# A change to a kernel

A Trainium2 kernel in raw Bass. Each change is traced through the code before it is run; then its result is given, and at the end why.

## The inputs

From the reference program:

~~~python
D_MODEL = 1024
BATCH = 1
SEQ = 512
DEPTH = 1
GRID_W = 64
CTX_LEN = 256
EPS = 1e-6
ROPE_BASE = 10000.0
Q_BLOCK = 128
N_MOD = 6
S5_WIDTH = D_MODEL // 4
S5_GROUP = 16
S5_GROUPS = S5_WIDTH // S5_GROUP
S5_STATE = 64
S5_DT_MIN = 0.001
S5_DT_MAX = 0.1
DIFF_HEADS = 4
DIFF_HEAD_DIM = 64
DIFF_V_DIM = 2 * DIFF_HEAD_DIM
DIFF_QK_WIDTH = DIFF_HEADS * 2 * DIFF_HEAD_DIM
DIFF_WIDTH = DIFF_HEADS * DIFF_V_DIM
DIFF_SCALE = DIFF_HEAD_DIM ** -0.5
MLA_HEADS = 4
MLA_Q_RANK = D_MODEL // 4
MLA_KV_RANK = D_MODEL // 8
MLA_NOPE = 64
MLA_ROPE = 32
MLA_V = 64
MLA_WIDTH = MLA_HEADS * MLA_V
MLA_SCALE = (MLA_NOPE + MLA_ROPE) ** -0.5
MIX_WIDTH = S5_WIDTH + DIFF_WIDTH + MLA_WIDTH
IN_SIZES = (S5_WIDTH, DIFF_QK_WIDTH, DIFF_QK_WIDTH, DIFF_WIDTH, MLA_Q_RANK, MLA_KV_RANK, MLA_ROPE)
IN_WIDTH = sum(IN_SIZES)
MOE_GROUPS = 4
MOE_PER_GROUP = 8
MOE_EXPERTS = MOE_GROUPS * MOE_PER_GROUP
MOE_TOP_K = 2
MOE_HIDDEN = D_MODEL // 2
kernel_name = "hybrid_s5_diffattn_mla_hmoe_dit"
~~~

The reference program's inputs, by name, type and shape:

~~~text
x: float32 [1, 512, 1024]
c: float32 [1, 1024]
ctx: float32 [1, 256, 1024]
c_ctx: float32 [1024]
w_mod: float32 [1, 1024, 6144]
b_mod: float32 [1, 6144]
norm_mix_g: float32 [1, 1024]
norm_ffn_g: float32 [1, 1024]
w_in: float32 [1, 1024, 2208]
s5_a_re: float32 [1, 2, 16, 64]
s5_a_im: float32 [1, 2, 16, 64]
s5_log_step: float32 [1, 2, 16]
s5_b_re: float32 [1, 2, 16, 64, 16]
s5_b_im: float32 [1, 2, 16, 64, 16]
s5_c_re: float32 [1, 2, 16, 16, 64]
s5_c_im: float32 [1, 2, 16, 16, 64]
s5_d: float32 [1, 256]
s5_w_glu: float32 [1, 256, 256]
s5_b_glu: float32 [1, 256]
diff_lambda: float32 [1, 4, 64]
diff_subln_g: float32 [1, 128]
mla_q_norm_g: float32 [1, 256]
mla_w_uq: float32 [1, 256, 384]
mla_kv_norm_g: float32 [1, 128]
mla_w_ukv: float32 [1, 128, 512]
w_out: float32 [1, 1024, 1024]
moe_w_group: float32 [1, 1024, 4]
moe_b_group: float32 [1, 4]
moe_w_router: float32 [1, 1024, 32]
moe_b_router: float32 [1, 32]
moe_w1: float32 [1, 32, 1024, 512]
moe_w3: float32 [1, 32, 1024, 512]
moe_w2: float32 [1, 32, 512, 1024]
final_norm_g: float32 [1024]
~~~

## The kernel

This version passes the check below. Parts that the changes do not touch are left out, as marked.

~~~python
import math
from contextlib import ExitStack
import concourse.bass as bass
from concourse import mybir
F32 = mybir.dt.float32
I32 = mybir.dt.int32
ALU = mybir.AluOpType
ACT = mybir.ActivationFunctionType
AX = mybir.AxisListType
P = 128
D = 1024
KD = D // P
LAT, CTX = 512, 256
TOK = CTX + LAT
NT, NCT = TOK // P, CTX // P
NLT = LAT // P
# ... lines 17 to 19 left out
S5W, GRP, NG, NS = 256, 16, 16, 64
NPAIR = NG // 2
CH = 8
NCH = TOK // CH
NCC = CTX // CH
NCL = LAT // CH
NPOW = CH + 1
# ... lines 27 to 30 left out
QRANK, KVRANK = 256, 128
DSCALE = DHD ** -0.5
MSCALE = MQ ** -0.5
LAM_INIT = 0.8 - 0.6 * math.exp(-0.3 * 0)
NE, EPG, NGR = 32, 8, 4
TOPK = 2
NBLK = NE + (LAT * TOPK - NE) // P
# ... lines 38 to 42 left out
R_SD, R_BGLU, R_QN, R_KVN, R_SUB, R_ARE, R_AIM, NROW = 80, 82, 84, 86, 87, 88, 104, 120
M_SH, M_SC, M_G, F_SH, F_SC, F_G = range(6)
# ... lines 45 to 48 left out
    ins = [("in", Z_Q - S5W, S5W), ("in", Z_Q, 512), ("in", Z_K, 512), ("in", Z_V, 512), ("in", Z_M, Z_ALL - Z_M)]
    return mod(0) + ins + mod(1) + mod(2) + [("out", 0), ("out", 1)]
def build(nc, a, out):
    ctx = ExitStack()
    sems = {}
    def sem(name):
        if name not in sems:
            sems[name] = ctx.enter_context(nc.semaphore(name))
        return sems[name]
# ... lines 58 to 64 left out
        def settle(self):
            self.eng.wait_ge(self.sem, self.n)
    with ctx:
        def sb(name, shape, dt=F32):
            return ctx.enter_context(nc.sbuf_tensor(name, shape, dt))
        RING = 3
        W = sb("W", [P, RING, 4096])
        HTR = sb("HTR", [P, 6144])
        QKV = sb("QKV", [P, 8192])
        MP = sb("MP", [P, 7168])
        S5R = sb("S5R", [P, 9984])
        ZR = sb("ZR", [P, 1984])
        CST = sb("CST", [P, 3 * P])
        ident, ones, tri = CST[:, 0:P], CST[:, P:2 * P], CST[:, 2 * P:3 * P]
# ... lines 79 to 83 left out
        modc = sb("modc", [P, 48, 2])
        gmc = sb("gmc", [P, KD, 2])
        gfc = sb("gfc", [P, KD])
# ... lines 87 to 104 left out
        QR = sb("QR", [P, 2, 512])
        io_i = sb("io_i", [P, NBLK], I32)
# ... lines 107 to 117 stand in the diff
            return PS[:, 512 * b + off:512 * b + off + n]
        hT = HTR[:, :].rearrange("p (k t) -> p k t", k=KD)
# ... lines 120 to 134 left out
        UT = S5R[:, 0:1536].rearrange("p (h j c) -> p h j c", h=2, j=CH)
        UU = S5R[:, 1536:3072].rearrange("p (g c) -> p g c", g=NG)
        yacc = S5R[:, 3072:4096].rearrange("p (g c) -> p g c", g=NG)
        CL = S5R[:, 4096:6400].rearrange("p (r q k n) -> p r q k n", r=2, q=NPAIR, k=NPOW)
        PBT = S5R[:, 6400:8448].rearrange("p (r q s) -> p r q s", r=2, q=NPAIR)
        TPL = S5R[:, 6400:8448].rearrange("p (g m) -> p g m", g=NG)
# ... lines 141 to 149 left out
        HH = MP[:, X0 + 3072:X0 + 3072 + 2 * NPAIR * (NCH + 1)].rearrange("p (r q c) -> p r q c", r=2, q=NPAIR)
# ... lines 151 to 159 left out
        GF = QKV[:, 4096:5120]
# ... lines 161 to 164 left out
        hg = S5R[:, 2048:3072]
        hgT = S5R[:, 3072:4096].rearrange("p (k s) -> p k s", k=KD)
# ... lines 167 to 173 stand in the diff
        mask = rt[:, 144:272].rearrange("p (t e) -> p t e", t=NLT)
        oneh = rt[:, 272:528].rearrange("p (k t e) -> p k t e", k=TOPK, t=NLT)
        emsk = rt[:, 528:656].rearrange("p (t e) -> p t e", t=NLT)
# ... lines 177 to 185 stand in the diff
        junk = rt[:, 2304:3328]
        junk2 = HTR[:, 4096:5120]
# ... lines 188 to 193 stand in the diff
        u_d = dram("u_d", [2 * P, CH, NCH])
        k_d = dram("k_d", [2, 2 * GRP, NPAIR, KW])
# ... lines 196 to 215 stand in the diff
        zi = {w: n for n, w in enumerate(ztiles)}
        turns = [w for w in ztiles if w[0] in ("q", "k", "m", "uq", "ukv")]
# ... lines 218 to 233 left out
        for g, b0 in ((1, 1), (2, 10)):
# ... lines 235 to 240 left out
        def used(n):
            what = plan[n]
            if what[0] == "out":
                return sem("op"), 2 * NLT
            if what[0] == "in":
                kind = "uqkvm"[[Z_Q - S5W, Z_Q, Z_K, Z_V, Z_M].index(what[1])]
                return sem("z"), max(i for w, i in zi.items() if w[0] == kind) + 1
            return sem("mod_used"), KD // 2 * what[1] + what[2] + 1
        block = ctx.enter_context(nc.Block())
        @block.sync
        def _(sp):
# ... lines 252 to 256 left out
            for n, what in enumerate(plan):
# ... lines 258 to 267 left out
                if what[0] == "mod":
                    _, g, r = what
                    src = a["w_mod"][0][2 * P * r:2 * P * (r + 1), 2048 * g:2048 * (g + 1)]
                    sp.dma_start(mslot(n), src.rearrange("(k p) n -> p k n", p=P)).then_inc(sem(f"ring_in{n % RING}"), 16)
# ... lines 272 to 275 left out
                    src = a["w_out"][0][:, 512 * what[1]:512 * (what[1] + 1)]
                sp.dma_start(wslot(n, src.shape[1]), src.rearrange("(k p) n -> p k n", p=P)).then_inc(
# ... lines 278 to 306 stand in the diff
                    sp.dma_start(yk_of[t][:, k, :], pair_d[k * LAT + t * P:k * LAT + (t + 1) * P, :]).then_inc(
                        sem(f"tile_in{t}"), 16)
            for t in range(NLT):
                sp.wait_ge(*((sem("fin"), t + 1) if t < 2 else (sem("fin_v"), t - 1)))
                sp.dma_start(out[0, t * P:(t + 1) * P, :], XN[:, t, :]).then_inc(sem("out_done"), 16)
            sp.wait_ge(sem("out_done"), 16 * NLT)
        @block.gpsimd
        def _(pool):
# ... lines 315 to 321 left out
                               pattern=[[-1, P]], channel_multiplier=1).then_inc(sem("ident"), 1)
# ... lines 323 to 339 left out
            st(pool.iota(io_i[:, :], pattern=[[1, NBLK]], base=0, channel_multiplier=0))
            for k in range(TOPK):
# ... lines 342 to 347 stand in the diff
            pool.memset(S5R[0:2 * GRP, 4096:4096 + 7 * NPAIR * GRP], 0.0).then_inc(sem("kz"), 1)
# ... lines 349 to 356 left out
            for r, name in enumerate(("s5_c_re", "s5_c_im")):
                for twice in range(2):
                    small(cn[:, 4 * r:4 * r + 4, NS * twice:NS * (twice + 1)],
# ... lines 360 to 365 stand in the diff
            small(wukv[:, :], a["mla_w_ukv"][0], "small_in")
# ... lines 367 to 371 left out
            for h in range(2):
                pool.dma_start(u_d[h * P:(h + 1) * P], UT[:, h]).then_inc(sem("u_out"), 16)
# ... lines 374 to 388 left out
            pool.wait_ge(sem("yacc"), 4)
            yv = y_d.rearrange("(g n) j c -> j n g c", n=GRP)
            for j in range(CH):
                pool.dma_start(yv[j], yacc[GRP * j:GRP * (j + 1)]).then_inc(sem("y_out"), 16)
# ... lines 393 to 398 stand in the diff
            pool.wait_ge(sem("xh_out"), 16 * NLT)
            pool.wait_ge(sem("xhf_tr"), NLT)
            pool.memset(hg, 0.0).then_inc(sem("hg_clear"), 1)
            pool.wait_ge(sem("slots_clear"), 16)
            for k in range(TOPK):
                pool.wait_ge(sem("pos_k"), k + 1)
                for t in range(NLT):
                    pool.indirect_dma_start(slot_d, bass.IndirectOffsetOnAxis(pos_k[:, k, t:t + 1], 0),
                                            pair_i[:, k, t, :], None, bounds_check=NBLK * P - 1,
                                            oob_is_err=False).then_inc(sem("slot_out"), 16)
            pool.wait_ge(sem("slot_out"), 16 * TOPK * NLT)
            pool.dma_start(slots[:, :, :], slot_d.rearrange("(r b) c -> r b c", r=P)).then_inc(sem("slot_in"), 16)
# ... lines 411 to 417 stand in the diff
                if not isinstance(count, int):
                    cell = cells.setdefault(sm.name, len(cells) + 1)
                    pool.tensor_tensor(held[:, cell:cell + 1], held[:, 0:1], held[:, 0:1], ALU.add)
            def entry(b, c):
                return slots[:, b:b + 1, c] if isinstance(b, int) else slots[:, bass.ds(b, 1), c]
            def gather(b):
                pool.tensor_copy(gidx[:, :], entry(b, 0)).then_inc(sem("gidx"), 1)
# ... lines 425 to 451 stand in the diff
                pool.wait_ge(sem("normed"), t + 1)
                pool.tensor_tensor(XN[:, t, :], XN[:, t, :], fng, ALU.mult).then_inc(sem("fin"), 1)
        @block.tensor
        def _(pe):
            mm, tr = pe.matmul, pe.transpose
            pe.wait_ge(sem("ident"), 1)
            pe.wait_ge(sem("c_in"), 32)
            tr(bank(1, R_BMOD), rows[0:R_BMOD, :], ident[0:R_BMOD, 0:R_BMOD]).then_inc(sem("c_t"), 1)
# ... lines 460 to 469 left out
                ins.then_inc(sem("mod_used"), 1)
# ... lines 471 to 478 left out
                    pe.wait_ge(sem("hT_a"), t - 2)
                    pe.wait_ge(sem("hT_d"), t - 2)
# ... lines 481 to 486 left out
            tr(bank(0, NROW), rows[0:NROW, :], ident[0:NROW, 0:NROW]).then_inc(sem("cols_t"), 1)
            pe.wait_ge(sem("lsb"), 1)
            tr(bank(7, 16), lsb[:, :, :].rearrange("p g s -> p (g s)"), ident[0:16, 0:16]).then_inc(sem("ls_t"), 1)
# ... lines 490 to 493 left out
            mod_rows(0, 3, 6)
# ... lines 495 to 502 stand in the diff
                    pe.wait_ge(sem("z_free"), n - 3)
# ... lines 504 to 512 stand in the diff
                ins.then_inc(sem("z"), 1)
# ... lines 514 to 517 left out
            pe.wait_ge(sem("bc"), 1)
# ... lines 519 to 558 left out
                    pe.wait_ge(sem("yacc"), 2)
# ... lines 560 to 593 left out
            def s5_outputs(d):
# ... lines 595 to 611 stand in the diff
            for t in range(NCT, NT):
# ... lines 613 to 635 left out
            pe.wait_ge(sem("yacc"), 4)
# ... lines 637 to 756 left out
            pe.wait_ge(sem("mask"), 1)
            for t in range(NLT):
# ... lines 759 to 831 stand in the diff
            def small(dst, src, name):
# ... lines 833 to 854 left out
                act.wait_ge(sem("mod_used"), KD // 2 * (g + 1))
# ... lines 856 to 878 left out
                ins.then_inc(sem("hT_a"), 1)
# ... lines 880 to 994 left out
            act.wait_ge(sem("gfc"), 1)
            for t in range(NLT):
                act.wait_ge(sem("xn"), 2 * t + 2)
                root_ms(XN[:, t, :], D, sml[:, 32 + t:33 + t], "xn_ms", junk2)
                if t >= 1:
                    for t2 in ([t - 1] if t < NLT - 1 else [t - 1, t]):
                        act.wait_ge(sem("xhf_tr"), t2 + 1)
                        for k in range(4):
                            ins = A(hfT[:, k, t2 * P:(t2 + 1) * P], bank(4 + 2 * (t2 % 2), P, k * P), ACT.Identity,
                                    scale=gfc[:, k:k + 1], bias=modc[:, 8 * F_SH + k, 0:1])
                        ins.then_inc(sem("hfT_a"), 1)
            act.wait_ge(sem("g_in"), 1)
            A(gra, gra, ACT.Exp).then_inc(sem("g_exp"), 1)
# ... lines 1008 to 1041 stand in the diff
            for t in range(NLT):
                act.wait_ge(sem("x_out"), t + 1)
# ... lines 1044 to 1047 left out
        def _(dve):
            V = nc.vector
            st = Chain(dve, "dve_steps")
            tt, ts, stt, cp = V.tensor_tensor, V.tensor_scalar, V.scalar_tensor_tensor, V.tensor_copy
            def bc(ap, n, axis):
                x = ap.unsqueeze(axis)
                shape = list(x.shape)
                shape[axis] = n
                return x.to_broadcast(shape)
# ... lines 1057 to 1127 left out
            dve.wait_ge(sem("modc"), 1)
# ... lines 1129 to 1133 left out
            for t in range(NT):
# ... lines 1135 to 1139 left out
                ins.then_inc(sem("hT_d"), 1)
            dve.wait_ge(sem("ct_t"), 1)
            ctv = PS[:, 3072:4096].rearrange("p (i q g n) -> p i q g n", i=8, q=4, g=2)
            for g2 in range(2):
                s = slice(NS * g2, NS * g2 + NS)
                for i in range(8):
                    r, d, hf = i // 4, i // 2 % 2, i % 2
                    ins = cp(BC[s, 2 + r, NPAIR * d + 4 * hf:NPAIR * d + 4 * hf + 4, :], ctv[s, i, :, g2, :])
# ... lines 1148 to 1157 stand in the diff
            def s5_setup(d, between=lambda i: None):
                q0 = NPAIR * d
# ... lines 1160 to 1234 left out
                    dve.wait_ge(sem("bc"), 1)
# ... lines 1236 to 1281 left out
                    dve.wait_ge(sem("yy"), 2 * d + h + 1)
# ... lines 1283 to 1285 left out
                        cp(dst, src).then_inc(sem("yacc"), 1)
                    else:
                        tt(dst, src, dst, ALU.add).then_inc(sem("yacc"), 1)
# ... lines 1289 to 1433 left out
                            ALU.mult).then_inc(sem("gfc"), 1)
# ... lines 1435 to 1470 left out
            dve.wait_ge(sem("gfc"), 1)
# ... lines 1472 to 1484 left out
            st(ts(tri_inc[0:NE, :], ident[0:NE, 0:NE], 1.0, None, ALU.mult))
# ... lines 1486 to 1491 stand in the diff
            st.settle()
# ... lines 1493 to 1522 left out
            first_max(oneh[:, 1], emsk, NE, wts[:, 6, :], ra)
# ... lines 1524 to 1535 stand in the diff
            st(ts(wts[:, 2, :], wts[:, 4, :], 1.0, None, ALU.add))
# ... lines 1537 to 1539 left out
            st(V.reciprocal(wts[:, 0, :], wts[:, 3, :]))
# ... lines 1541 to 1554 stand in the diff
                st(ts(blk, pos, -(P - 1) / 2.0, 1.0 / P, ALU.add, ALU.mult))
                st(ts(pos, pos, float(NBLK), None, ALU.mult))
                st.settle()
                st(ts(blk, blk, MAGIC, MAGIC, ALU.add, ALU.subtract))
# ... lines 1559 to 1598 stand in the diff
            for t in range(NLT):
                dve.wait_ge(sem(f"tile_in{t}"), 16 + 16 * TOPK)
# ... lines 1601 to 1603 left out
                stt(XN[:, t, :], y1, wts[:, 1, t:t + 1], XN[:, t, :], ALU.mult, ALU.add).then_inc(sem("x_out"), 1)
# ... lines 1605 to 1631 left out
~~~

## The check

Each version is built for the chip and then run in the instruction-level simulator with its race detector on. The run must end, and the outputs must be finite and agree with the reference within bounds. A version can fail by a data race, a semaphore race, a deadlock, NaN or inf, wrong values, a read of memory that it has not written, or a refusal by the build. The simulator fills memory that was never written with NaN and refuses most reads of bytes that still belong to an earlier tile.

## Change 1, to the kernel above

~~~diff
--- before.py
+++ after.py
@@ -107,11 +107,10 @@
         io_f = sb("io_f", [P, NBLK])
         pair_i = sb("pair_i", [P, TOPK, NLT, 2], I32)
         slots = sb("slots", [P, NBLK, 2], I32)
-        btab = sb("btab", [1, NBLK + 1], I32)
+        btab = sb("btab", [1, NBLK + 2], I32)
         pos_k = sb("pos_k", [P, TOPK, NLT], I32)
         gidx = sb("gidx", [P, 1], I32)
         sidx = sb("sidx", [P, 1], I32)
-        sidx_last = sb("sidx_last", [P, 1], I32)
         held = sb("held", [1, 8])
         PS = ctx.enter_context(nc.psum_tensor("PS", [P, 4096], F32))
         def bank(b, n=512, off=0):
@@ -167,7 +166,6 @@
         hid = S5R[:, 4096:4608]
         hidT = S5R[:, 4608:5120].rearrange("p (k s) -> p k s", k=4)
         ysb = S5R[:, 5120:6144]
-        ysb_last = S5R[:, 6656:7680]
         sg = S5R[:, 6144:6656]
         rt = S5R[:, 6656:9984]
         logit = rt[:, 0:144].rearrange("p (t e) -> p t e", t=NLT)
@@ -177,9 +175,13 @@
         ra = rt[:, 656:784].rearrange("p (t e) -> p t e", t=NLT)
         rb = rt[:, 784:912].rearrange("p (t e) -> p t e", t=NLT)
         tri_inc, tri128 = rt[:, 1000:1032], rt[:, 1032:1064]
-        nb_b, nbv, endv = rt[:, 1064:1192], rt[:, 1192:1193], rt[:, 1193:1194]
-        nbt = rt[:, 1194:1198]
-        cmpb = rt[:, 1200:1200 + NBLK + 1]
+        fb_b, hb_b = rt[:, 1064:1192], rt[:, 1320:1448]
+        fhv, endv = rt[:, 1192:1194], rt[:, 1194:1196]
+        nbt, left = rt[:, 1196:1200], rt[:, 1448:1449]
+        cmpf, cmph = rt[:, 1456:1456 + NBLK], rt[:, 1200:1200 + NBLK + 2]
+        triI128, rest128 = rt[:, 1504:1536], rt[:, 1536:1568]
+        tdb = rt[:, 1576:1640]
+        wexp, nful = rt[:, 1568:1569], rt[:, 1569:1570]
         goh = rt[:, 1260:1276].rearrange("p (t g) -> p t g", t=NLT)
         gra = rt[:, 1276:1292].rearrange("p (t g) -> p t g", t=NLT)
         gidxf = rt[:, 1292:1308].rearrange("p (t g) -> p t g", t=NLT)
@@ -188,6 +190,7 @@
         rp = MP[:, 5648:6672].rearrange("p (i n) -> p i n", i=4)
         jk = MP[:, 6672:6928]
         wts = sb("wts", [P, 8, NLT])
+        fcp = sb("fcp", [P, 2, KD])
         yk_of = [buf[:, 2048 * i:2048 * i + 2048].rearrange("p (k d) -> p k d", k=TOPK) for buf in (MP, HTR) for i in range(2)]
         def dram(name, shape, dt=F32):
             return nc.dram_tensor(name, shape, dt).ap()
@@ -196,20 +199,20 @@
         y_d = dram("y_d", [2 * P, CH, NCL])
         xh_d = dram("xh_d", [LAT, D])
         slot_d = dram("slot_d", [NBLK * P, 2], I32)
-        pair_d = dram("pair_d", [TOPK * LAT, D])
+        pair_d = dram("pair_d", [TOPK * LAT + 1, D])
+        perm_d = dram("perm_d", [2, D])
         plan = stream_plan()
         NL = len(plan)
         at = {what: n for n, what in enumerate(plan)}
-        W1S, W3S, W2S = NL % RING, (NL + 1) % RING, (NL + 2) % RING
-        w1s = W[:, W1S, :].rearrange("p (k h) -> p k h", k=KD)
-        w3s = W[:, W3S, :].rearrange("p (k h) -> p k h", k=KD)
-        w2s = W[:, W2S, :].rearrange("p (k d) -> p k d", k=4)
-        w2_last = W[:, W1S, :].rearrange("p (k d) -> p k d", k=4)
+        KH = KD // 2
+        w13 = W[:, 0:2, :].rearrange("p m (k h) -> p m k h", k=KD)
+        w2s = W[:, 2, :].rearrange("p (k d) -> p k d", k=4)
         def wslot(n, width=512):
             return W[:, n % RING, 0:KD * width].rearrange("p (k n) -> p k n", k=KD)
         def mslot(n):
             return W[:, n % RING, :].rearrange("p (k n) -> p k n", k=2)
-        ztiles = [("u", h) for h in range(4)]
+        U_ORDER = (0, 2, 1, 3)
+        ztiles = [("u", h) for h in U_ORDER]
         ztiles += [("q", t) for t in range(NCT, NT)] + [("k", t) for t in range(NT)]
         ztiles += [("v", t) for t in range(NT)] + [("m", t) for t in range(NT)]
         ztiles += [("uq", t) for t in range(NCT, NT)] + [("ukv", t) for t in range(NT)]
@@ -278,29 +281,48 @@
                     sem(f"ring_in{n % RING}"), 16)
             sp.wait_ge(sem("b6"), six_n[("o", DH - 1)] + 1)
             sp.dma_start(fng, a["final_norm_g"].partition_broadcast(P)).then_inc(sem("fng_in"), 16)
+            def load13(e, m, piece):
+                src = a["moe_w1" if m == 0 else "moe_w3"][0]
+                src = src[e:e + 1] if isinstance(e, int) else src[bass.ds(e, 1)]
+                src = src.rearrange("e (p k) n -> p (e k) n", k=KD)[:, KH * piece:KH * (piece + 1), :]
+                sp.dma_start(w13[:, m, KH * piece:KH * (piece + 1), :], src).then_inc(sem(f"w13_in{piece}"), 16)
+            def load2(e):
+                src = a["moe_w2"][0]
+                src = src[e:e + 1] if isinstance(e, int) else src[bass.ds(e, 1)]
+                sp.dma_start(w2s, src.rearrange("e (p k) n -> p (e k) n", k=4)).then_inc(sem("w2_in"), 16)
+            slot_free = [NL - 1 - (NL - 1 - m) % RING for m in range(RING)]
+            sp.wait_ge(*used(slot_free[1]))
+            load13(0, 1, 0)
+            load13(0, 1, 1)
+            sp.wait_ge(*used(slot_free[0]))
+            load13(0, 0, 0)
+            load13(0, 0, 1)
+            sp.wait_ge(*used(slot_free[2]))
+            load2(0)
             sp.wait_ge(sem("routed"), 1)
-            last2 = sp.value_load(btab[0:1, NBLK:NBLK + 1], min_val=LAT * TOPK // P - 2, max_val=NBLK - 2)
-            def load(dst, name, b, used, loaded, count):
-                e = sp.value_load(btab[0:1, b:b + 1] if isinstance(b, int) else btab[0:1, bass.ds(b, 1)],
-                                  min_val=0, max_val=NE - 1)
-                if used is not None:
-                    sp.wait_ge(sem(used), count)
-                src = a[name][0][bass.ds(e, 1)].rearrange("e (k p) n -> p (e k) n", p=P)
-                sp.dma_start(dst, src).then_inc(sem(loaded), 16)
-            sp.wait_ge(*used(NL - 3))
-            load(w1s, "moe_w1", 0, None, "w1_in", 0)
-            sp.wait_ge(*used(NL - 2))
-            sp.wait_ge(sem("hg_in"), 16)
-            load(w3s, "moe_w3", 0, None, "w3_in", 0)
-            sp.wait_ge(*used(NL - 1))
-            load(w2s, "moe_w2", 0, None, "w2_in", 0)
-            load(w1s, "moe_w1", 1, "w1_used", "w1_in", 1)
-            load(w3s, "moe_w3", 1, "w3_used", "w3_in", 1)
-            with sp.Fori(2, last2 + 2) as b:
-                load(w1s, "moe_w1", b, "w1_used", "w1_in", b)
-                load(w3s, "moe_w3", b, "w3_used", "w3_in", b)
-                load(w2s, "moe_w2", b - 1, "w2_used", "w2_in", b - 1)
-            load(w2_last, "moe_w2", last2 + 1, "w1_used", "w2_last", last2 + 2)
+            nful = sp.value_load(btab[0:1, NBLK:NBLK + 1], min_val=0, max_val=NBLK - 5) + 2
+            nblk = sp.value_load(btab[0:1, NBLK + 1:NBLK + 2], min_val=0, max_val=NBLK - 5) + 5
+            def expert(b):
+                return sp.value_load(btab[0:1, b:b + 1] if isinstance(b, int) else btab[0:1, bass.ds(b, 1)],
+                                     min_val=0, max_val=NE - 1)
+            def next13(b):
+                e = expert(b)
+                for piece in range(2):
+                    sp.wait_ge(sem("w13_used"), 2 * b + piece - 1)
+                    for m in range(2):
+                        load13(e, m, piece)
+            def next2(b):
+                e = expert(b)
+                sp.wait_ge(sem("w2_used"), b)
+                load2(e)
+            next13(1)
+            with sp.Fori(2, nful + 1) as b:
+                next13(b)
+                next2(b - 1)
+            next2(nful)
+            with sp.Fori(nful + 1, nblk) as b:
+                next13(b)
+                next2(b)
             sp.wait_ge(sem("moe_done"), 1)
             for t in range(NLT):
                 for k in range(TOPK):
@@ -342,6 +364,9 @@
                 st(pool.iota(pair_i[:, k, :, 0], pattern=[[P, NLT]], base=0, channel_multiplier=1))
                 st(pool.iota(pair_i[:, k, :, 1], pattern=[[P, NLT]], base=k * LAT, channel_multiplier=1))
             st(pool.memset(slots[:, :, :], SLOT_NONE))
+            st.settle()
+            st(pool.memset(slots[0:1, :, 0], 0))
+            st(pool.memset(slots[0:1, :, 1], TOPK * LAT))
             st.settle()
             pool.memset(epsb[:, :], EPS).then_inc(sem("consts"), 1)
             pool.dma_start(slot_d.rearrange("(r b) c -> r b c", r=P), slots[:, :, :]).then_inc(sem("slots_clear"), 16)
@@ -360,6 +385,7 @@
                           a[name][0].rearrange("d (h g) n p -> (g n) (d h) p", h=2), "cn_in")
             for r, name in enumerate(("s5_b_re", "s5_b_im")):
                 small(BC[:, r], a[name][0].rearrange("d (q g) p n -> (g p) (d q) n", g=2), "b_in")
+            pool.wait_ge(sem("mod_used"), KD // 2)
             small(GM[:, :], a["b_mod"][0][M_G * D:(M_G + 1) * D].partition_broadcast(P), "gm_in")
             small(wglu[:, :, :], a["s5_w_glu"][0].rearrange("(k p) n -> p k n", p=P), "small_in")
             small(wuq[:, :, :], a["mla_w_uq"][0].rearrange("(k p) n -> p k n", p=P), "small_in")
@@ -393,6 +419,13 @@
             pool.wait_ge(sem("y_out"), 16 * CH)
             for h in range(2):
                 pool.dma_start(YT[:, h], y_d[h * P:(h + 1) * P]).then_inc(sem("y_in"), 16)
+            pool.wait_ge(sem("gfc"), 1)
+            with nc.allow_non_contiguous_dma(reason="two columns of 1024"):
+                pool.dma_start(perm_d[0].rearrange("(k p) -> p k", p=P), gfc[:, :]).then_inc(sem("perm_out"), 16)
+                pool.dma_start(perm_d[1].rearrange("(k p) -> p k", p=P), modc[:, 8 * F_SH:8 * F_SH + KD, 0]).then_inc(
+                    sem("perm_out"), 16)
+            pool.wait_ge(sem("perm_out"), 32)
+            pool.dma_start(fcp[:, :, :], perm_d.rearrange("r (p k) -> p r k", p=P)).then_inc(sem("perm_in"), 16)
             for t in range(NLT):
                 pool.wait_ge(sem("xhf"), t + 1)
                 pool.dma_start(xh_d[t * P:(t + 1) * P, :], xhf[:, t, :]).then_inc(sem("xh_out"), 16)
@@ -411,7 +444,7 @@
             pool.wait_ge(sem("slot_in"), 16)
             pool.wait_ge(sem("routed"), 1)
             pool.wait_ge(sem("hg_clear"), 1)
-            last2 = pool.value_load(btab[0:1, NBLK:NBLK + 1], min_val=LAT * TOPK // P - 2, max_val=NBLK - 2)
+            nblk = pool.value_load(btab[0:1, NBLK + 1:NBLK + 2], min_val=0, max_val=NBLK - 5) + 5
             cells = {}
             def hold(sm, count):
                 pool.wait_ge(sm, count)
@@ -425,27 +458,27 @@
                 hold(sem("gidx"), b + 1)
                 pool.indirect_dma_start(hg, None, xh_d, bass.IndirectOffsetOnAxis(gidx[:, 0:1], 0),
                                         bounds_check=LAT - 1, oob_is_err=False).then_inc(sem("hg_in"), 16)
-            def scatter(b, ysb=ysb, sidx=sidx, last=False):
-                if not isinstance(b, int) and not last:
+            def scatter(b):
+                if not isinstance(b, int):
                     hold(sem("y_sc"), 16 * b)
                 pool.tensor_copy(sidx[:, :], entry(b, 1)).then_inc(sem("sidx"), 1)
                 hold(sem("sidx"), b + 1)
                 hold(sem("ysb"), 2 * b + 2)
                 pool.indirect_dma_start(pair_d, bass.IndirectOffsetOnAxis(sidx[:, 0:1], 0), ysb, None,
-                                        bounds_check=TOPK * LAT - 1, oob_is_err=False).then_inc(sem("y_sc"), 16)
+                                        bounds_check=TOPK * LAT, oob_is_err=False).then_inc(sem("y_sc"), 16)
             gather(0)
             hold(sem("hg_tr"), 1)
             gather(1)
             hold(sem("hg_tr"), 2)
             gather(2)
             scatter(0)
-            with pool.Fori(1, last2) as b:
+            with pool.Fori(1, nblk - 2) as b:
                 hold(sem("hg_tr"), b + 2)
                 gather(b + 2)
                 scatter(b)
-            scatter(last2)
-            scatter(last2 + 1, ysb_last, sidx_last, True)
-            hold(sem("y_sc"), 16 * (last2 + 2))
+            scatter(nblk - 2)
+            scatter(nblk - 1)
+            hold(sem("y_sc"), 16 * nblk)
             pool.memset(gidx[:, :], 0).then_inc(sem("moe_done"), 1)
             pool.wait_ge(sem("fng_in"), 16)
             for t in range(2):
@@ -495,8 +528,6 @@
             turn_mod(0, 7)
             for t in range(3, NT):
                 turn_tokens(t)
-            pe.wait_ge(sem("hT_a"), NT)
-            pe.wait_ge(sem("hT_d"), NT)
             def z_bank(w):
                 n = zi[w]
                 if n >= 4:
@@ -504,9 +535,11 @@
                 return bank(n % 4)
             n = at[("in", 0, S5W)]
             ring_wait(n)
-            for h in range(4):
+            for h in U_ORDER:
                 dst = z_bank(("u", h))
                 t0, nt = (0, 512) if h % 2 == 0 else (512, 256)
+                pe.wait_ge(sem("hT_a"), (t0 + nt) // P)
+                pe.wait_ge(sem("hT_d"), (t0 + nt) // P)
                 for k in range(KD):
                     ins = mm(dst[:, 0:nt], wslot(n, S5W)[:, k, (h // 2) * P:(h // 2 + 1) * P], hT[:, k, t0:t0 + nt],
                              start=(k == 0), stop=(k == KD - 1))
@@ -595,17 +628,20 @@
                 pe.wait_ge(sem("t_in"), 16 * CH * (d + 1))
                 pe.wait_ge(sem("hh"), d + 1)
                 k0, c0 = (1, NCC - 1) if d == 0 else (0, NCC + 1)
-                for g2 in range(2):
-                    if d == 1:
-                        pe.wait_ge(sem("yacc"), 2)
-                    s = slice(NS * g2, NS * g2 + NS)
+                if d == 1:
+                    pe.wait_ge(sem("yacc"), 2)
+                for q in range(NPAIR):
+                    for g2 in range(2):
+                        mm(bank(7 - g2, NCL, q * NCL), TPL[:, 2 * q + g2, :], UU[:, 2 * q + g2, NCC:NCH], start=(q == 0),
+                           stop=False, skip_group_check=True)
+                for r in range(2):
                     for q in range(NPAIR):
-                        dst = bank(7 - g2, NCL, q * NCL)
-                        mm(dst, TPL[:, 2 * q + g2, :], UU[:, 2 * q + g2, NCC:NCH], start=True, stop=False)
-                        for r in range(2):
-                            ins = mm(dst, CL[s, r, q, k0:k0 + CH, :].rearrange("p k n -> p (k n)"),
-                                     HH[s, r, q, c0:c0 + NCL], start=False, stop=(r == 1))
-                    ins.then_inc(sem("yy"), 1)
+                        for g2 in range(2):
+                            s = slice(NS * g2, NS * g2 + NS)
+                            ins = mm(bank(7 - g2, NCL, q * NCL), CL[s, r, q, k0:k0 + CH, :].rearrange("p k n -> p (k n)"),
+                                     HH[s, r, q, c0:c0 + NCL], start=False, stop=(r == 1), skip_group_check=True)
+                            if r == 1 and q == NPAIR - 1:
+                                ins.then_inc(sem("yy"), 1)
             for t in range(NCT, NT):
                 project("q", t)
             s5_kernel(0)
@@ -759,73 +795,92 @@
                 ins = mm(PS[0:NE, 2560:2561], mask[:, t, :], ones[:, 0:1], start=(t == 0), stop=(t == NLT - 1))
             ins.then_inc(sem("cnt"), 1)
             pe.wait_ge(sem("nb"), 1)
-            mm(PS[0:NE, 2562:2563], tri_inc[0:NE, :], nbv[0:NE, 0:1], start=True, stop=True).then_inc(sem("ends"), 1)
+            ends = PS[0:NE, 2562:2564]
+            mm(ends, tri_inc[0:NE, :], fhv[0:NE, :], start=True, stop=False)
+            mm(ends[:, 1:2], ones[0:NE, 0:NE], fhv[0:NE, 0:1], start=False, stop=True).then_inc(sem("ends"), 1)
             for t in range(NLT):
                 dst = bank(6, NE, t * NE)
-                mm(dst, nb_b[0:NE, :], tri128[0:NE, :], start=True, stop=False)
+                mm(dst, fb_b[0:NE, :], tri128[0:NE, :], start=True, stop=False)
                 for t2 in range(t):
                     mm(dst, ones, mask[:, t2, :], start=False, stop=False)
-                ins = mm(dst, tri, mask[:, t, :], start=False, stop=True)
-            ins.then_inc(sem("place"), 1)
+                mm(dst, tri, mask[:, t, :], start=False, stop=True)
+            mm(bank(6, NE, 128), fb_b[0:NE, :], triI128[0:NE, :], start=True, stop=True)
+            mm(bank(6, NE, 160), fb_b[0:NE, :], rest128[0:NE, :], start=True, stop=False)
+            mm(bank(6, NE, 160), hb_b[0:NE, :], tri128[0:NE, :], start=False, stop=True).then_inc(sem("place"), 1)
             pe.wait_ge(sem("cmp"), 1)
-            mm(PS[0:1, 3584:3584 + NBLK + 1], ones[0:NE, 0:1], cmpb[0:NE, :], start=True, stop=True).then_inc(sem("bt"), 1)
+            mm(PS[0:1, 3584:3584 + NBLK + 2], ones[0:NE, 0:1], cmph[0:NE, :], start=True, stop=False)
+            mm(PS[0:1, 3584:3584 + NBLK], wexp[0:NE, :], cmpf[0:NE, :], start=False, stop=True).then_inc(sem("bt"), 1)
             pe.wait_ge(sem("routed"), 1)
-            last2 = pe.value_load(btab[0:1, NBLK:NBLK + 1], min_val=LAT * TOPK // P - 2, max_val=NBLK - 2)
+            nful = pe.value_load(btab[0:1, NBLK:NBLK + 1], min_val=0, max_val=NBLK - 5) + 2
+            nblk = pe.value_load(btab[0:1, NBLK + 1:NBLK + 2], min_val=0, max_val=NBLK - 5) + 5
             def turn_rows(b):
                 pe.wait_ge(sem("hg_in"), 16 * b + 16)
                 if not isinstance(b, int) or b >= 1:
                     pe.wait_ge(sem("hgT_a"), b)
                     pe.wait_ge(sem("hgT_d"), b)
                 for k in range(KD):
-                    ins = tr(bank(k // 4, P, (k % 4) * P), hg[:, k * P:(k + 1) * P], ident)
+                    ins = tr(bank(k // 4, P, (k % 4) * P), hg.rearrange("p (q k) -> p k q", k=KD)[:, k, :], ident)
                 ins.then_inc(sem("hg_tr"), 1)
-            def up(b):
+            def up(b, half):
                 pe.wait_ge(sem("hgT_a"), b + 1)
                 pe.wait_ge(sem("hgT_d"), b + 1)
                 if not isinstance(b, int) or b >= 1:
                     pe.wait_ge(sem("hid"), b)
-                pe.wait_ge(sem("w1_in"), 16 * b + 16)
-                for k in range(KD):
-                    ins = mm(bank(2), hgT[:, k, :], w1s[:, k, :], start=(k == 0), stop=(k == KD - 1))
-                ins.then_inc(sem("w1_used"), 1)
-                pe.wait_ge(sem("w3_in"), 16 * b + 16)
-                for k in range(KD):
-                    ins = mm(bank(3), hgT[:, k, :], w3s[:, k, :], start=(k == 0), stop=(k == KD - 1))
-                ins.then_inc(sem("w3_used"), 1)
-            def turn_hid(b):
+                for piece in range(2):
+                    pe.wait_ge(sem(f"w13_in{piece}"), 32 * b + 32)
+                    for k in range(KH * piece, KH * (piece + 1)):
+                        for m in range(2):
+                            if half:
+                                r = slice(64 * m, 64 * m + 64)
+                                four = w13[:, :, k, :].rearrange("p w (q f) -> p w f q", f=4)
+                                ins = mm(PS[r, 1024:1536].rearrange("p (w f q) -> p w f q", w=2, f=2), hgT[:, k, 0:64],
+                                         four[:, :, 2 * m:2 * m + 2, :], start=(k == 0), stop=(k == KD - 1))
+                            else:
+                                ins = mm(bank(2 + m), hgT[:, k, :], w13[:, m, k, :], start=(k == 0), stop=(k == KD - 1))
+                    ins.then_inc(sem("w13_used"), 1)
+            def turn_hid(b, half):
                 pe.wait_ge(sem("hid"), b + 1)
-                for k in range(4):
-                    ins = tr(bank(4, P, k * P), hid[:, k * P:(k + 1) * P], ident)
+                for k in range(2 if half else 4):
+                    cols_k = hid[:, k * P:(k + 1) * P] if half else hid.rearrange("p (q f) -> p f q", f=4)[:, k, :]
+                    ins = tr(bank(4, P, k * P), cols_k, ident)
                 ins.then_inc(sem("hid_t"), 1)
-            def down(b, w2s=w2s, b0=5, last=False):
+            def down(b, half):
                 pe.wait_ge(sem("hidT"), b + 1)
-                if last:
-                    pe.wait_ge(sem("w2_last"), 16)
+                pe.wait_ge(sem("w2_in"), 16 * b + 16)
+                if not isinstance(b, int) or b >= 1:
+                    pe.wait_ge(sem("ysb"), 2 * b)
+                if half:
+                    for k in range(4):
+                        for n in range(2):
+                            ins = mm(PS[64 * n:64 * n + 64, 2560:3072], hidT[:, k % 2, 64 * (k // 2):64 * (k // 2) + 64],
+                                     w2s[:, k, 512 * n:512 * (n + 1)], start=(k == 0), stop=(k == 3))
                 else:
-                    pe.wait_ge(sem("w2_in"), 16 * b + 16)
-                    if not isinstance(b, int) or b >= 1:
-                        pe.wait_ge(sem("ysb"), 2 * b)
-                for n in range(2):
-                    for k in range(4):
-                        ins = mm(bank(b0 + n), hidT[:, k, :], w2s[:, k, 512 * n:512 * (n + 1)], start=(k == 0), stop=(k == 3))
+                    for n in range(2):
+                        for k in range(4):
+                            ins = mm(bank(5 + n), hidT[:, k, :], w2s[:, k, 512 * n:512 * (n + 1)], start=(k == 0), stop=(k == 3))
                 ins.then_inc(sem("w2_used"), 1)
             turn_rows(0)
-            up(0)
+            up(0, False)
             turn_rows(1)
-            turn_hid(0)
-            up(1)
-            turn_rows(2)
-            down(0)
-            turn_hid(1)
-            with pe.Fori(2, last2 + 1) as b:
-                up(b)
+            turn_hid(0, False)
+            with pe.Fori(1, nful) as b:
+                up(b, False)
                 turn_rows(b + 1)
-                down(b - 1)
-                turn_hid(b)
-            up(last2 + 1)
-            down(last2)
-            turn_hid(last2 + 1)
-            down(last2 + 1, w2_last, 0, True)
+                down(b - 1, False)
+                turn_hid(b, False)
+            up(nful, True)
+            turn_rows(nful + 1)
+            down(nful - 1, False)
+            turn_hid(nful, True)
+            down(nful, True)
+            with pe.Fori(nful + 1, nblk - 1) as b:
+                up(b, True)
+                turn_rows(b + 1)
+                turn_hid(b, True)
+                down(b, True)
+            up(nblk - 1, True)
+            turn_hid(nblk - 1, True)
+            down(nblk - 1, True)
         @block.scalar
         def _(act):
             A = nc.scalar.activation
@@ -1008,34 +1063,40 @@
             act.wait_ge(sem("e_in"), 1)
             A(wts[:, 4, :], wts[:, 4, :], ACT.Exp).then_inc(sem("e_exp"), 1)
             act.wait_ge(sem("routed"), 1)
-            last2 = act.value_load(btab[0:1, NBLK:NBLK + 1], min_val=LAT * TOPK // P - 2, max_val=NBLK - 2)
+            act.wait_ge(sem("perm_in"), 16)
+            nful = act.value_load(btab[0:1, NBLK:NBLK + 1], min_val=0, max_val=NBLK - 5) + 2
+            nblk = act.value_load(btab[0:1, NBLK + 1:NBLK + 2], min_val=0, max_val=NBLK - 5) + 5
             def rows_T(b):
                 act.wait_ge(sem("hg_tr"), b + 1)
                 for k in range(4):
-                    ins = A(hgT[:, k, :], bank(0, P, k * P), ACT.Identity, scale=gfc[:, k:k + 1],
-                            bias=modc[:, 8 * F_SH + k, 0:1])
+                    ins = A(hgT[:, k, :], bank(0, P, k * P), ACT.Identity, scale=fcp[:, 0, k:k + 1], bias=fcp[:, 1, k:k + 1])
                 ins.then_inc(sem("hgT_a"), 1)
-            def silu(b):
-                act.wait_ge(sem("w1_used"), b + 1)
+            def silu(b, half):
+                n = 256 if half else 512
+                act.wait_ge(sem("w13_used"), 2 * b + 2)
                 if not isinstance(b, int) or b >= 1:
                     act.wait_ge(sem("hid"), b)
-                A(sg, bank(2), ACT.Silu).then_inc(sem("sg"), 1)
-            def hidden_T(b):
+                A(sg[:, 0:n], bank(2, n), ACT.Silu).then_inc(sem("sg"), 1)
+            def hidden_T(b, half):
+                n = 2 if half else 4
                 act.wait_ge(sem("hid_t"), b + 1)
-                A(hidT.rearrange("p k s -> p (k s)"), bank(4), ACT.Copy).then_inc(sem("hidT"), 1)
+                if not isinstance(b, int) or b >= 1:
+                    act.wait_ge(sem("w2_used"), b)
+                A(hidT[:, 0:n, :].rearrange("p k s -> p (k s)"), bank(4, n * P), ACT.Copy).then_inc(sem("hidT"), 1)
             rows_T(0)
-            silu(0)
+            silu(0, False)
             rows_T(1)
-            hidden_T(0)
-            silu(1)
-            rows_T(2)
-            hidden_T(1)
-            with act.Fori(2, last2 + 1) as b:
-                silu(b)
+            hidden_T(0, False)
+            with act.Fori(1, nful) as b:
+                silu(b, False)
                 rows_T(b + 1)
-                hidden_T(b)
-            silu(last2 + 1)
-            hidden_T(last2 + 1)
+                hidden_T(b, False)
+            with act.Fori(nful, nblk - 1) as b:
+                silu(b, True)
+                rows_T(b + 1)
+                hidden_T(b, True)
+            silu(nblk - 1, True)
+            hidden_T(nblk - 1, True)
             def scale(t):
                 act.wait_ge(sem("f_root"), t + 1)
                 A(XN[:, t, :], XN[:, t, :], ACT.Copy, scale=sml[:, 44 + t:45 + t]).then_inc(sem("normed"), 1)
@@ -1148,10 +1209,10 @@
                     if (g2, i) != (1, 7):
                         st(ins)
             ins.then_inc(sem("bc"), 1)
-            for h in range(4):
-                dve.wait_ge(sem("z"), h + 1)
+            for n, h in enumerate(U_ORDER):
+                dve.wait_ge(sem("z"), n + 1)
                 c0, nc_ = (0, 64) if h % 2 == 0 else (64, 32)
-                cp(UT[:, h // 2, :, c0:c0 + nc_], bank(h, nc_ * CH).rearrange("p (c j) -> p j c", j=CH)).then_inc(
+                cp(UT[:, h // 2, :, c0:c0 + nc_], bank(n, nc_ * CH).rearrange("p (c j) -> p j c", j=CH)).then_inc(
                     sem("z_free"), 1)
             st(V.memset(ZR[:, 0:512], 0.0))
             s5p_b = MP[:, X0 + 4352:X0 + 4608]
@@ -1486,6 +1547,10 @@
             st(ts(tri128[0:NE, :], tri[0:NE, 0:NE], float(P), None, ALU.mult))
             st.settle()
             st(tt(tri_inc[0:NE, :], tri_inc[0:NE, :], tri[0:NE, 0:NE], ALU.add))
+            st(ts(wexp[0:NE], ident[0:NE, NE - 1:NE], -float(NE), 1.0, ALU.mult, ALU.add))
+            st.settle()
+            st(ts(triI128[0:NE, :], tri_inc[0:NE, :], float(P), None, ALU.mult))
+            st(ts(rest128[0:NE, :], tri_inc[0:NE, :], -float(P), float(P), ALU.mult, ALU.add))
             dve.wait_ge(sem("small_in"), 16 * 7)
             dve.wait_ge(sem("logits"), 1)
             st(tt(logit, bank(0, 144).rearrange("p (t e) -> p t e", t=NLT), bc(brt[:, :], NLT, 1), ALU.add))
@@ -1524,12 +1589,20 @@
             tt(mask, oneh[:, 0], oneh[:, 1], ALU.add).then_inc(sem("mask"), 1)
             tt(wts[:, 4, :], wts[:, 6, :], wts[:, 5, :], ALU.subtract).then_inc(sem("e_in"), 1)
             dve.wait_ge(sem("cnt"), 1)
+            cnt = PS[0:NE, 2560:2561]
             for i in range(LAT // P):
-                st(ts(nbt[0:NE, i:i + 1], PS[0:NE, 2560:2561], float(P * i), None, ALU.is_gt))
-            st.settle()
-            st(V.tensor_reduce(nbv[0:NE], nbt[0:NE, :], AX.X, ALU.add))
-            st.settle()
-            cp(nb_b[0:NE, :], nbv[0:NE].to_broadcast([NE, P])).then_inc(sem("nb"), 1)
+                st(ts(nbt[0:NE, i:i + 1], cnt, float(P * i + 64), None, ALU.is_gt))
+            st.settle()
+            st(V.tensor_reduce(left[0:NE], nbt[0:NE, :], AX.X, ALU.add))
+            st.settle()
+            st(tt(fhv[0:NE, 0:1], left[0:NE], ident[0:NE, 0:1], ALU.max))
+            st.settle()
+            st(stt(left[0:NE], fhv[0:NE, 0:1], -float(P), cnt, ALU.mult, ALU.add))
+            st(cp(fb_b[0:NE, :], fhv[0:NE, 0:1].to_broadcast([NE, P])))
+            st.settle()
+            st(ts(fhv[0:NE, 1:2], left[0:NE], 0.0, None, ALU.is_gt))
+            st.settle()
+            cp(hb_b[0:NE, :], fhv[0:NE, 1:2].to_broadcast([NE, P])).then_inc(sem("nb"), 1)
             dve.wait_ge(sem("g_exp"), 1)
             dve.wait_ge(sem("e_exp"), 1)
             st(V.tensor_reduce(wts[:, 3, :], gra, AX.X, ALU.add))
@@ -1541,14 +1614,26 @@
             st.settle()
             st(tt(wts[:, 1, :], wts[:, 4, :], wts[:, 0, :], ALU.mult))
             dve.wait_ge(sem("ends"), 1)
-            st(cp(endv[0:NE], PS[0:NE, 2562:2563]))
-            st.settle()
-            st(ts(cmpb[0:NE, 0:NBLK], io_f[0:NE, :], endv[0:NE], None, ALU.is_ge))
-            cp(cmpb[0:NE, NBLK:NBLK + 1], nbv[0:NE]).then_inc(sem("cmp"), 1)
+            st(cp(endv[0:NE], PS[0:NE, 2562:2564]))
+            st.settle()
+            st(ts(cmpf[0:NE], io_f[0:NE, :], endv[0:NE, 0:1], None, ALU.is_ge))
+            st(ts(cmph[0:NE, 0:NBLK], io_f[0:NE, :], endv[0:NE, 1:2], None, ALU.is_ge))
+            st(cp(cmph[0:NE, NBLK:NBLK + 1], fhv[0:NE, 0:1]))
+            st.settle()
+            tt(cmph[0:NE, NBLK + 1:NBLK + 2], fhv[0:NE, 0:1], fhv[0:NE, 1:2], ALU.add).then_inc(sem("cmp"), 1)
             dve.wait_ge(sem("place"), 1)
+            placed = bank(6, NLT * NE).rearrange("p (t e) -> p t e", t=NLT)
+            st(cp(tdb, bank(6, 2 * NE, 128)))
+            st.settle()
+            st(tt(emsk, placed, bc(tdb[:, 0:NE], NLT, 1), ALU.is_ge))
+            st.settle()
+            st(tt(emsk, emsk, bc(tdb[:, NE:], NLT, 1), ALU.mult))
+            st.settle()
+            st(tt(emsk, emsk, placed, ALU.add))
+            st.settle()
             for k in range(TOPK):
                 pos, blk = rb[:, k, 0:NLT], rb[:, 2 + k, 0:NLT]
-                st(tt(ra, oneh[:, k], bank(6, NLT * NE).rearrange("p (t e) -> p t e", t=NLT), ALU.mult))
+                st(tt(ra, oneh[:, k], emsk, ALU.mult))
                 st.settle()
                 st(V.tensor_reduce(pos, ra, AX.X, ALU.add))
                 st.settle()
@@ -1559,40 +1644,56 @@
                 st.settle()
                 stt(pos_k[:, k, :], blk, -float(P * NBLK - 1), pos, ALU.mult, ALU.add).then_inc(sem("pos_k"), 1)
             dve.wait_ge(sem("bt"), 1)
-            st(cp(btab[:, 0:NBLK], PS[0:1, 3584:3584 + NBLK]))
-            ts(btab[:, NBLK:], PS[0:1, 3584 + NBLK:3584 + NBLK + 1], -2.0, None, ALU.add).then_inc(sem("routed"), 1)
+            st(ts(nful[0:1], PS[0:1, 3584 + NBLK:3584 + NBLK + 1], -2.0, 0.0, ALU.add, ALU.max))
+            st(ts(left[0:1], PS[0:1, 3584 + NBLK + 1:3584 + NBLK + 2], -5.0, None, ALU.add))
+            st(ts(btab[:, 0:NBLK], PS[0:1, 3584:3584 + NBLK], float(NE - 1), None, ALU.min))
+            st.settle()
+            st(cp(btab[:, NBLK:NBLK + 1], nful[0:1]))
+            st.settle()
+            tt(btab[:, NBLK + 1:NBLK + 2], nful[0:1], left[0:1], ALU.max).then_inc(sem("routed"), 1)
             dve.wait_ge(sem("routed"), 1)
-            last2 = dve.value_load(btab[0:1, NBLK:NBLK + 1], min_val=LAT * TOPK // P - 2, max_val=NBLK - 2)
+            dve.wait_ge(sem("perm_in"), 16)
+            n_full = dve.value_load(btab[0:1, NBLK:NBLK + 1], min_val=0, max_val=NBLK - 5) + 2
+            n_blk = dve.value_load(btab[0:1, NBLK + 1:NBLK + 2], min_val=0, max_val=NBLK - 5) + 5
             def rows_T(b):
                 dve.wait_ge(sem("hg_tr"), b + 1)
                 for k in range(4, KD):
-                    ins = ts(hgT[:, k, :], bank(1, P, (k - 4) * P), gfc[:, k:k + 1], modc[:, 8 * F_SH + k, 0:1],
-                             ALU.mult, ALU.add)
+                    ins = ts(hgT[:, k, :], bank(1, P, (k - 4) * P), fcp[:, 0, k:k + 1], fcp[:, 1, k:k + 1], ALU.mult, ALU.add)
                 ins.then_inc(sem("hgT_d"), 1)
-            def hidden(b):
+            def hidden(b, half):
                 dve.wait_ge(sem("sg"), b + 1)
-                dve.wait_ge(sem("w3_used"), b + 1)
-                tt(hid, sg, bank(3), ALU.mult).then_inc(sem("hid"), 1)
-            def results(b, ysb=ysb, last=False):
+                if half:
+                    tt(hid[:, 0:256], sg[:, 0:256], bank(2, 256, 256), ALU.mult).then_inc(sem("hid"), 1)
+                else:
+                    tt(hid, sg, bank(3), ALU.mult).then_inc(sem("hid"), 1)
+            def results(b, half):
                 dve.wait_ge(sem("w2_used"), b + 1)
-                if not last and (not isinstance(b, int) or b >= 1):
+                if not isinstance(b, int) or b >= 1:
                     dve.wait_ge(sem("y_sc"), 16 * b)
                 for n in range(2):
-                    tt(ysb[:, 512 * n:512 * n + 512], bank((0 if last else 5) + n), GF[:, 512 * n:512 * n + 512], ALU.mult).then_inc(
-                        sem("ysb"), 1)
+                    c = slice(512 * n, 512 * n + 512)
+                    if half:
+                        r = slice(64 * n, 64 * n + 64)
+                        tt(ysb[0:64, c], PS[r, 2560:3072], GF[r, c], ALU.mult).then_inc(sem("ysb"), 1)
+                    else:
+                        tt(ysb[:, c], bank(5 + n), GF[:, c], ALU.mult).then_inc(sem("ysb"), 1)
             rows_T(0)
-            hidden(0)
+            hidden(0, False)
             rows_T(1)
-            hidden(1)
-            rows_T(2)
-            results(0)
-            with dve.Fori(2, last2 + 1) as b:
-                hidden(b)
+            with dve.Fori(1, n_full) as b:
+                hidden(b, False)
                 rows_T(b + 1)
-                results(b - 1)
-            hidden(last2 + 1)
-            results(last2)
-            results(last2 + 1, ysb_last, True)
+                results(b - 1, False)
+            hidden(n_full, True)
+            rows_T(n_full + 1)
+            results(n_full - 1, False)
+            results(n_full, True)
+            with dve.Fori(n_full + 1, n_blk - 1) as b:
+                hidden(b, True)
+                rows_T(b + 1)
+                results(b, True)
+            hidden(n_blk - 1, True)
+            results(n_blk - 1, True)
             def last_root(t):
                 dve.wait_ge(sem("f_ms"), t + 1)
                 V.reciprocal(sml[:, 44 + t:45 + t], sml[:, 40 + t:41 + t]).then_inc(sem("f_root"), 1)
~~~

### Trace

1. Inventory of the diff.
- Buffers: `btab` grows to NBLK+2, `sidx_last` and `ysb_last` go, and new rt slices and `fcp` appear. `pair_d` gains one row and `perm_d` is new.
- Weights: `w13` covers W slots 0 and 1, `w2s` slot 2. `U_ORDER` reorders the u tiles.
- SP: prefetch of expert 0, then `next13`/`next2` loops.
- Pool: slot row 0 defaults, a `mod_used` wait, the perm DMAs, new loop bounds.
- PE: u waits, `s5_outputs` order, routing matmuls, full and half blocks (banks 0-6).
- ACT and DVE: matching full/half loops, `fcp`, block placement.

2. u tiles. Order 0,2,1,3 uses banks 0,1,2,3 through `zi`. Tiles 0 and 2 need tokens 0-511 and wait for hT_a/hT_d 4; the others wait for 6. DVE reads `bank(n)` after z n+1 and uses h for the destination, which agrees. Could banks 0 and 1 still hold turned tokens 4 or 5? The turning banks are left out. The wait `t - 2` shows three buffers, so two-bank buffers starting at bank 0 or 2 would leave banks 0 and 1 free once t=3 is read. `used` for kind u still gives 4.

3. s5_outputs. One `start` at q=0 per bank clears the bank's bits. The other TPL products find them clear and overwrite, then both CL products accumulate. This is the first-matmul-only idiom of the Trainium skill's PSUM page, on disjoint columns. Among the CL products, row tiles 0 and 64 write banks 7 and 6 respectively, never one bank together. The incs give 2 per d, bank 7 first, matching `2 * d + h + 1`.

4. Routing arithmetic. F = number of i with count > 128i+64, forced to at least 1 for expert 0. The remainder is at most 64, H = remainder > 0. Count 150: F=1, left=22, H=1. Count 100: F=1, left=-28, H=0. Count 512: F=4, H=0.
`ends` column 0 is the inclusive sum of F; column 1 is the inclusive sum of H plus total F. For b below total F, cmph is 0 and cmpf counts experts ended (expert 31 is not among them). Above it, wexp sums to 31-31=0 and cmph counts. Past the end gives 32, cut to 31 by `min`.
Placement: `placed` at or above 128·inclF moves by 128·(totF-inclF)+128·exclH, landing in slots 0-63 of the half block. Correct.

5. Bounds. Total blocks stay at or below 39, as ceil(count/128) with the forced block. btab[39]=max(F-2,0) and btab[40]=max(that, total-5), both within 34, so nful≥2 and nblk≥nful+3. If F=1, block 1 is a half block run as full, which is a superset. Each Fori has at least one trip.

6. rt overlaps. fb_b 1064:1192, fhv 1192:1194, endv 1194:1196, nbt 1196:1200, cmph 1200:1241, goh 1260, hb_b 1320:1448, left 1448, cmpf 1456:1495, triI128 1504, rest128 1536, wexp 1568, nful 1569, tdb 1576:1640, junk 2304. All are disjoint. triI128, rest128 and wexp are settled long before `nb` lets PE read them. cnt in bank 5 is read by the `stt` before `nb`, and PE writes `ends` only after it. Two groups close on a subset of columns (`ends[:,1:2]`, the first NBLK columns of bt); the data and bits are right. Whether a builder check objects is not printed.

7. Permutation. hg columns 8q+k go to hgT[q,k]; weight rows are `(p k)`, 8p+k. perm_d holds features as k·128+p and is read back as 8p+k into fcp. The two out-DMAs share a semaphore but the full 32 is awaited. ACT and DVE both wait for perm_in. Is modc's F_SH row ordered before the Pool DMA? Only gfc is awaited. The writer is left out; ACT itself reads both after the same gfc wait.

8. Half up. For m=0, PSUM rows 0:64, and for m=1, rows 64:128, of bank 2: w·256+f·128+q, N=512. They are different quadrants, so both `start`s are independent. silu takes columns 0:256, hidden takes 256:512 after `sg`, so ACT and DVE do not meet in the bank. Transposes k=0,1 yield f=k in columns 0:64 and f=2+k in 64:128. down uses `hidT[:, k % 2, 64 * (k // 2)...]`, giving f=k. w2 rows are 4p+k. Consistent. Results: PS and GF both at partition 64, output at 0; one PSUM operand and one SBUF, which is legal by the pages.

9. Semaphores by hand. Take nful=3, nblk=7. PE: turn0, up0, turn1, hid0; b=1: up1, turn2, down0, hid1; b=2: up2, turn3, down1, hid2; up3, turn4, down2, hid3, down3; b=4: up4, turn5, hid4, down4; b=5: up5, turn6, hid5, down5; up6, hid6, down6.
DVE: rows0, hidden0, rows1; {h1,r2,res0},{h2,r3,res1}; h3,r4,res2,res3; {h4,r5,res4},{h5,r6,res5}; h6,res6. ACT counts agree.
SP: 13(1); 13(2),2(1); 13(3),2(2); 2(3); 13(4),2(4); 13(5),2(5); 13(6),2(6). The piece wait 2b+piece-1 is exactly block b-1's use. w13_in full count 32b+32 covers both DMAs. up5 needs next2(4), which waits w2_used 4 = down3, already issued. No cycle.
Pool: gather(b+2) waits hg_tr b+2, then scatter(b). turn5 needs gather5, behind scatter2, needing res2, and down2 precedes. No cycle.

10. Reuse hazards. hidT overwrite: waits w2_used b. Bank 4: down(b-1) waits hidT b before turn_hid(b). hid overwrite: sg implies up(b) completed, and matmuls complete in order after turn_hid(b-1). ysb and sidx: y_sc 16b, for expression b also. Banks 5,6: ysb 2b. Bank 2: hid b. All closed.

11. Slots. Row 0 of each block defaults to token 0 and destination 1024, inside pair_d's 1025 rows. Repeated trash writes are in separate DMAs ordered by y_sc. The memsets are separated by settle and precede slots_clear. Stale ysb rows 64-127 were written by full block 0 and their slots are SLOT_NONE.

12. Prefetch. NL=19: slot_free = 18, 16, 17; used gives op 8, mod_used 12, op 8. These are the last ring readers. An alias of W between then and `routed` is not printed. The rearrange `e (p k) n -> p (e k) n` merges a size-one e with k of another stride; old code had matching strides. A merge over size one is harmless in meaning; the builder's treatment is not shown. The Pool wait for mod_used 4 needs PE's first modulation group; whether that needs a later Pool load is left out, though GM and the mixer weights are not inputs of it.

13. Weighing. No fault is established. Residual risks are the subset-stop groups, the size-one merge and unseen aliases. The riskiest new access is the shared-bank half `up`, closed by `act.wait_ge(sem("w13_used"), 2 * b + 2)` and `pe.wait_ge(sem("hid"), b)`. The forecast is a pass.

Verdict before the run: it passes the check (chance of passing: 79 in 100).

### Result

The version passed the check. It also gave the right result on a Trainium2 chip.

## Why change 1 passed

A near version failed with a data race:

~~~text
PsumBankConflict: PSUM bank conflict (core 0): Activation READ(PS) and the earlier DVE READ(PS) both use PSUM bank 4, partitions 0-31, and nothing orders them: the earlier instruction is DVE instruction #841 and engine Activation is only synchronized with DVE instructions through #836.
Prior Instruction I-4669 : DVE TensorCopy wait:S[hid_t]>=1 out=[dt.float32@S5R_set+4864:[[9984, 128], [1, 256]]] in=[dt.float32@PS_set+2304:[[4096, 128], [1, 256]]]  update:S[hidT_d]++1
[cut]
~~~

From that version to this one (the hunks that bear on the fault; 2 others are left out):

~~~diff
--- before.py
+++ after.py
@@ -840,14 +841,10 @@
             def turn_hid(b, half):
                 pe.wait_ge(sem("hid"), b + 1)
-                for k in range(4):
-                    if half:
-                        ins = tr(PS[0:64, 2048 + k * P:2048 + (k + 1) * P], hid[:, 0:256].rearrange("p (q k) -> p k q", k=4)[:, k, :],
-                                 ident)
-                    else:
-                        ins = tr(bank(4, P, k * P), hid.rearrange("p (q k) -> p k q", k=4)[:, k, :], ident)
+                for k in range(2 if half else 4):
+                    cols_k = hid[:, k * P:(k + 1) * P] if half else hid.rearrange("p (q f) -> p f q", f=4)[:, k, :]
+                    ins = tr(bank(4, P, k * P), cols_k, ident)
                 ins.then_inc(sem("hid_t"), 1)
             def down(b, half):
-                pe.wait_ge(sem("hidT_a"), b + 1)
-                pe.wait_ge(sem("hidT_d"), b + 1)
+                pe.wait_ge(sem("hidT"), b + 1)
                 pe.wait_ge(sem("w2_in"), 16 * b + 16)
                 if not isinstance(b, int) or b >= 1:
@@ -1082,12 +1079,9 @@
                 A(sg[:, 0:n], bank(2, n), ACT.Silu).then_inc(sem("sg"), 1)
             def hidden_T(b, half):
+                n = 2 if half else 4
                 act.wait_ge(sem("hid_t"), b + 1)
                 if not isinstance(b, int) or b >= 1:
                     act.wait_ge(sem("w2_used"), b)
-                if half:
-                    A(hidT[0:64, :, 0:64], PS[0:64, 2048:2560].rearrange("p (k s) -> p k s", k=4)[:, :, 0:64], ACT.Copy).then_inc(
-                        sem("hidT_a"), 1)
-                else:
-                    A(hidT[:, 0:2, :].rearrange("p k s -> p (k s)"), bank(4, 256), ACT.Copy).then_inc(sem("hidT_a"), 1)
+                A(hidT[:, 0:n, :].rearrange("p k s -> p (k s)"), bank(4, n * P), ACT.Copy).then_inc(sem("hidT"), 1)
             rows_T(0)
             silu(0, False)
@@ -1673,13 +1667,4 @@
                 else:
                     tt(hid, sg, bank(3), ALU.mult).then_inc(sem("hid"), 1)
-            def hidden_T(b, half):
-                dve.wait_ge(sem("hid_t"), b + 1)
-                if not isinstance(b, int) or b >= 1:
-                    dve.wait_ge(sem("w2_used"), b)
-                if half:
-                    cp(hidT[64:128, :, 0:64], PS[0:64, 2048:2560].rearrange("p (k s) -> p k s", k=4)[:, :, 64:128]).then_inc(
-                        sem("hidT_d"), 1)
-                else:
-                    cp(hidT[:, 2:4, :].rearrange("p k s -> p (k s)"), bank(4, 256, 256)).then_inc(sem("hidT_d"), 1)
             def results(b, half):
                 dve.wait_ge(sem("w2_used"), b + 1)
@@ -1696,22 +1681,17 @@
             hidden(0, False)
             rows_T(1)
-            hidden_T(0, False)
             with dve.Fori(1, n_full) as b:
                 hidden(b, False)
                 rows_T(b + 1)
                 results(b - 1, False)
-                hidden_T(b, False)
             hidden(n_full, True)
             rows_T(n_full + 1)
             results(n_full - 1, False)
-            hidden_T(n_full, True)
             results(n_full, True)
             with dve.Fori(n_full + 1, n_blk - 1) as b:
                 hidden(b, True)
                 rows_T(b + 1)
-                hidden_T(b, True)
                 results(b, True)
             hidden(n_blk - 1, True)
-            hidden_T(n_blk - 1, True)
             results(n_blk - 1, True)
             def last_root(t):
~~~

The hidden transpose in PSUM bank 4 is where the near version broke. In the passing version one engine reads it: `A(hidT[:, 0:n, :].rearrange("p k s -> p (k s)"), bank(4, n * P), ACT.Copy).then_inc(sem("hidT"), 1)`. PE overwrites bank 4 only after `pe.wait_ge(sem("hidT"), b + 1)` in the preceding `down`. The kernel before the change also gave that read to Activation alone.

The near version split the copy. Activation read `bank(4, 256)` and DVE read `bank(4, 256, 256)`, both released by the same `hid_t`. The message names DVE TensorCopy #841, waiting `S[hid_t]>=1`, input PS+2304 = 2048+256, updating `hidT_d`: the first full block's `hidden_T(0, False)`. The Activation read is likely its `hidden_T` copy; the message prints no instruction for it. Disjoint columns do not help. The PSUM skill page makes the hazard bank × quadrant, reads against reads included, and the message applies the same rule.

The half path also changed so that one copy suffices. `up` places features so that two full transposes fill 128 partitions, and `down` reads `hidT[:, k % 2, 64 * (k // 2):64 * (k // 2) + 64]`. The other bank shared by these two engines, bank 2 in half blocks, is ordered by `dve.wait_ge(sem("sg"), b + 1)`. By the skill page the near version would likely collide on a chip too; not run.

The trace in hindsight. The forecast was right. Steps 8 and 10 decided it: step 8 orders the two readers of bank 2 and proves the feature mapping, and step 10 guards bank 4 through `hidT`. Neither says that bank 4 has a single reader in these loops, as before the change, the point on which the near version fell. Step 2's turning banks are inferred from `t - 2`, and steps 7 and 12 leave the `F_SH` writer, the aliases of W and the Pool wait to lines left out. The result settles that the build accepts the groups closed on a subset of columns and the size-one merge, and that those unseen lines caused no failure in the simulator or in the chip run.

To carry over. When one PSUM evacuation is split between ScalarE and VectorE, or one bank's readers change engine, check that every pair of readers of the same bank and quadrant on different engines is ordered, for instance by a semaphore, even for reads of disjoint columns.
